# Packing several query groups into one relative-bias unit, and building the units piecewise during the opening phase

A Trainium2 kernel in Tile, reviewed for correctness before it was run.

## The reference

~~~python
import math
import jax, jax.numpy as jnp
from jax import lax
import numpy as np
D_MODEL = 2048
BATCH = 1
SEQ = 512
DEPTH = 2
D_MIX = D_MODEL
HEAD_DIM = 128
N_HEADS_A = 8
N_HEADS_B = 8
D_A = N_HEADS_A * HEAD_DIM
D_B = N_HEADS_B * HEAD_DIM
IDX_HEADS = 16
IDX_DIM = 64
TOPK_MAX = 256
Q_BLOCK = 128
RET_CHUNK = 128
N_BUCKETS = 32
MAX_EXACT = 16
MAX_DISTANCE = 128
ROPE_BASE = 10000.0
EPS = 1e-6
IN_SIZES = (D_A, HEAD_DIM, HEAD_DIM, D_A, IDX_HEADS * IDX_DIM, IDX_DIM, IDX_HEADS, D_B, D_B, D_B, D_B)
N_IN = 2 * D_A + 2 * HEAD_DIM + IDX_HEADS * IDX_DIM + IDX_DIM + IDX_HEADS + 4 * D_B
kernel_name = "hymba_dsa_retnet_hybrid"
def rmsnorm(x, g):
    xf = x.astype(jnp.float32)
    y = xf * lax.rsqrt(jnp.mean(xf * xf, axis=-1, keepdims=True) + EPS)
    return (y * g.astype(jnp.float32)).astype(x.dtype)
def head_groupnorm(x, g):
    xf = x.astype(jnp.float32)
    mu = jnp.mean(xf, axis=-1, keepdims=True)
    var = jnp.mean(jnp.square(xf - mu), axis=-1, keepdims=True)
    y = (xf - mu) * lax.rsqrt(var + EPS)
    B, S, H, D = x.shape
    return (y.reshape(B, S, H * D) * g.astype(jnp.float32)).astype(x.dtype)
def rotary(x, pos):
    half = x.shape[-1] // 2
    inv = ROPE_BASE ** (-jnp.arange(half, dtype=jnp.float32) / half)
    ang = pos.astype(jnp.float32)[..., None] * inv
    cos = jnp.cos(ang)[:, :, None, :]
    sin = jnp.sin(ang)[:, :, None, :]
    xf = x.astype(jnp.float32)
    x1, x2 = xf[..., :half], xf[..., half:]
    return jnp.concatenate([x1 * cos - x2 * sin, x1 * sin + x2 * cos], axis=-1).astype(x.dtype)
def t5_bucket(rel):
    rel = jnp.maximum(rel, 0)
    relf = jnp.maximum(rel, 1).astype(jnp.float32)
    large = MAX_EXACT + (jnp.log(relf / MAX_EXACT) / math.log(MAX_DISTANCE / MAX_EXACT)
                         * (N_BUCKETS - MAX_EXACT)).astype(jnp.int32)
    large = jnp.minimum(large, N_BUCKETS - 1)
    return jnp.where(rel < MAX_EXACT, rel, large)
def sparse_attention(q, k, v, q_idx, k_idx, w_idx, pos, rel_bias):
    B, S, H, Dh = q.shape
    n_blk = S // Q_BLOCK
    top_k = min(TOPK_MAX, S // 4)
    scale = HEAD_DIM ** -0.5
    key_pos = jnp.arange(S)
    def block(xs):
        qb, qib, wb, pb, start = xs
        t = start + jnp.arange(Q_BLOCK)
        dots = jnp.einsum('bqhd,bsd->bqhs', qib, k_idx).astype(jnp.float32)
        I = jnp.einsum('bqh,bqhs->bqs', wb.astype(jnp.float32), jax.nn.relu(dots))
        causal = key_pos[None, :] <= t[:, None]
        I = jnp.where(causal[None], I, -jnp.inf)
        _, sel = lax.top_k(I, top_k)
        valid = sel <= t[None, :, None]
        ks = jax.vmap(lambda kb, ib: kb[ib])(k, sel)
        vs = jax.vmap(lambda vb, ib: vb[ib])(v, sel)
        ps = jax.vmap(lambda pb_, ib: pb_[ib])(pos, sel)
        bias = rel_bias[t5_bucket(pb[:, :, None] - ps)]
        bias = jnp.moveaxis(bias, -1, 2).astype(jnp.float32)
        logits = jnp.einsum('bqhd,bqkd->bqhk', qb, ks).astype(jnp.float32) * scale + bias
        logits = jnp.where(valid[:, :, None, :], logits, -jnp.inf)
        p = jax.nn.softmax(logits, axis=-1).astype(v.dtype)
        return jnp.einsum('bqhk,bqkd->bqhd', p, vs)
    def to_blocks(a):
        return a.reshape((B, n_blk, Q_BLOCK) + a.shape[2:]).swapaxes(0, 1)
    xs = (to_blocks(q), to_blocks(q_idx), to_blocks(w_idx), to_blocks(pos),
          jnp.arange(n_blk) * Q_BLOCK)
    out = lax.map(block, xs)
    return out.swapaxes(0, 1).reshape(B, S, H, Dh)
def retention(q, k, v):
    B, S, H, D = q.shape
    C = RET_CHUNK
    nC = S // C
    log_g = jnp.log1p(-jnp.exp2(-5.0 - jnp.arange(H, dtype=jnp.float32)))
    i = jnp.arange(C, dtype=jnp.float32)
    diff = i[:, None] - i[None, :]
    dmask = jnp.where(diff >= 0, jnp.exp(log_g[:, None, None] * jnp.maximum(diff, 0.0)), 0.0)
    qc = q.astype(jnp.float32).reshape(B, nC, C, H, D)
    kc = k.astype(jnp.float32).reshape(B, nC, C, H, D)
    vc = v.astype(jnp.float32).reshape(B, nC, C, H, D)
    s_in = jnp.einsum('bnihd,bnjhd->bnhij', qc, kc) * dmask
    intra = jnp.einsum('bnhij,bnjhd->bnihd', s_in, vc)
    zeta = jnp.exp(log_g[None, :] * (C - 1.0 - i)[:, None])
    u = jnp.einsum('bnjhd,bnjhe->bnhde', kc * zeta[None, None, :, :, None], vc)
    g_chunk = jnp.exp(log_g * C)[None, :, None, None]
    def step(R, u_n):
        return g_chunk * R + u_n, R
    _, R_prev = lax.scan(step, jnp.zeros((B, H, D, D), jnp.float32), u.swapaxes(0, 1))
    R_prev = R_prev.swapaxes(0, 1)
    xi = jnp.exp(log_g[None, :] * (i + 1.0)[:, None])
    cross = jnp.einsum('bnihd,bnhde->bnihe', qc, R_prev) * xi[None, None, :, :, None]
    return (intra + cross).reshape(B, S, H, D)
def setup_inputs(seed: int = 0) -> dict:
    key = jax.random.key(seed)
    ks = jax.random.split(key, 12)
    f32 = jnp.float32
    x = jax.random.normal(ks[0], (BATCH, SEQ, D_MODEL), f32)
    c = jax.random.normal(ks[1], (BATCH, D_MODEL), f32)
    positions = jnp.broadcast_to(jnp.arange(SEQ, dtype=jnp.int32)[None, :], (BATCH, SEQ))
    rel_bias = 0.5 * jax.random.normal(ks[2], (N_BUCKETS, N_HEADS_A), f32)
    norm_gain = 1.0 + 0.05 * jax.random.normal(ks[3], (DEPTH, D_MODEL), f32)
    w_mod = 0.5 * D_MODEL ** -0.5 * jax.random.normal(ks[4], (DEPTH, D_MODEL, 3 * D_MODEL), f32)
    b_mod = 0.02 * jax.random.normal(ks[5], (DEPTH, 3 * D_MODEL), f32)
    w_in = D_MODEL ** -0.5 * jax.random.normal(ks[6], (DEPTH, D_MODEL, N_IN), f32)
    q_norm_gain = 1.0 + 0.05 * jax.random.normal(ks[7], (DEPTH, HEAD_DIM), f32)
    k_norm_gain = 1.0 + 0.05 * jax.random.normal(ks[8], (DEPTH, HEAD_DIM), f32)
    ret_norm_gain = 1.0 + 0.05 * jax.random.normal(ks[9], (DEPTH, D_B), f32)
    w_out = D_MIX ** -0.5 * jax.random.normal(ks[10], (DEPTH, D_MIX, D_MODEL), f32)
    return {"x": x, "c": c, "positions": positions, "rel_bias": rel_bias,
            "norm_gain": norm_gain, "w_mod": w_mod, "b_mod": b_mod, "w_in": w_in,
            "q_norm_gain": q_norm_gain, "k_norm_gain": k_norm_gain,
            "ret_norm_gain": ret_norm_gain, "w_out": w_out}
def reference(x, c, positions, rel_bias, norm_gain, w_mod, b_mod, w_in,
              q_norm_gain, k_norm_gain, ret_norm_gain, w_out):
    B, S, _ = x.shape
    split_points = [int(p) for p in np.cumsum(IN_SIZES)[:-1]]
    c_act = jax.nn.silu(c)
    for l in range(DEPTH):
        mod = c_act @ w_mod[l] + b_mod[l]
        shift, scale, gate = jnp.split(mod, 3, axis=-1)
        h = rmsnorm(x, norm_gain[l]) * (1.0 + scale[:, None, :]) + shift[:, None, :]
        proj = h @ w_in[l]
        q_a, k_a, v_a, g_a, q_i, k_i, w_i, q_b, k_b, v_b, g_b = jnp.split(proj, split_points, axis=-1)
        q_a = rmsnorm(q_a.reshape(B, S, N_HEADS_A, HEAD_DIM), q_norm_gain[l])
        k_a = rmsnorm(k_a, k_norm_gain[l])
        att = sparse_attention(q_a, k_a, v_a, q_i.reshape(B, S, IDX_HEADS, IDX_DIM), k_i, w_i,
                               positions, rel_bias)
        y_a = att.reshape(B, S, D_A) * jax.nn.silu(g_a)
        q_b = rotary(q_b.reshape(B, S, N_HEADS_B, HEAD_DIM), positions)
        k_b = rotary(k_b.reshape(B, S, N_HEADS_B, HEAD_DIM), positions) * (HEAD_DIM ** -0.5)
        ret = retention(q_b, k_b, v_b.reshape(B, S, N_HEADS_B, HEAD_DIM))
        y_b = head_groupnorm(ret, ret_norm_gain[l]).astype(x.dtype) * jax.nn.silu(g_b)
        y = jnp.concatenate([y_a, y_b], axis=-1) @ w_out[l]
        x = x + gate[:, None, :] * y
    return x
_drawn_inputs = setup_inputs
def setup_inputs(seed=0):
    import zlib
    import numpy as np
    out = dict(_drawn_inputs(seed))
    spreads = {}
    factors = {'rel_bias': 3.762,
     'norm_gain': 2.748,
     'b_mod': 2.718,
     'q_norm_gain': 8.0,
     'k_norm_gain': 8.0,
     'ret_norm_gain': 5.435}
    for name, (base, spread) in spreads.items():
        noise = np.random.default_rng([zlib.crc32(name.encode()), seed]).standard_normal(out[name].shape)
        drawn = base * np.exp(spread * noise) if base else spread * noise
        out[name] = __import__('jax').numpy.asarray(drawn.astype(out[name].dtype))
    for name, factor in factors.items():
        out[name] = (out[name] * factor).astype(out[name].dtype)
    return out
~~~

## The kernel before

This version passed the check below.

Parts that the change does not touch are left out, as marked.

~~~python
import math
from collections import deque
from contextlib import ExitStack
import numpy as np
import concourse.bass as bass
import concourse.tile as tile
from concourse import mybir
from concourse._compat import with_exitstack
F32 = mybir.dt.float32
F32R = mybir.dt.float32r
BF = mybir.dt.bfloat16
I32 = mybir.dt.int32
AF = mybir.ActivationFunctionType
OP = mybir.AluOpType
PSUM = bass.MemoryType.PSUM
DRAM = bass.MemoryType.DRAM
AX = mybir.AxisListType
P = 128
T = 512
NB = T // P
D = 2048
KT = D // P
DEPTH = 2
HA = 8
HB = 8
N_IN = 7504
QA, KA, VA, GA, QI, KI, WI, QB, KB, VB, GB = (
    0, 1024, 1152, 1280, 2304, 3328, 3392, 3408, 4432, 5456, 6480)
EPS = 1e-6
NEG = -1e30
REPL = -3e38
TOPK = 128
TI = T - TOPK
GBUFS = 28
QC = 256
W12, W11, W22, S3, S1, S2, S4 = range(7)
SEVEN = [("P1", W11, "B11"), ("P6", S2, "T2"), ("P7", S3, "T3"), ("P5", S1, "T1"),
         ("P2", W12, "B21"), ("P4", W22, "T4"), ("P3", S4, "B22")]
BUD = 4.0
MWBUFS = 2
MODN = [{"QA": 0.5, "GA": 1.0, "GB": 1.5, "OUT": 1.65}, {"QK": 0.5, "GA": 1.0}]
DEBUG = False
PLAN = [("S", 0, 0), ("E", 0, 0, 2, 0), ("S", 0, 1), ("E", 0, 0, 2, 1), ("E", 1, 0, 2),
# ... lines 44 to 46 left out
NE = 8
EARLY = [max(it[3] for it in PLAN if it[0] == "E" and it[1] == i) for i in range(NE)]
FREE = (2, 3, 4)
RMOD = 4.0
RBIAS, KBIAS = 6.0, 3
REST = [(0, 2, k) for k in range(16)] + [(1, q, k) for k in range(16) for q in (0, 1)] + [(1, 2, k) for k in range(16)]
HVA = 2
M0AHEAD = 4
MX0 = 2
WA, WS, WL = 24, 4, 8
C_ID, C_C, C_CAUS, C_INV, C_THR, C_BLK, C_ONE, C_END = 0, 128, 144, 272, 273, 274, 278, 406
C_BM, C_NG, C_RG, C_QG, C_KG, C_RB, C_RS, C_TOP, C_ALL = 406, 502, 534, 550, 552, 554, 562, 570, 571
def shape_constants():
# ... lines 60 to 69 left out
    cst[:, C_THR] = -np.tile((np.array(thr, np.float64) - 0.5).astype(np.float32), 4)
# ... lines 71 to 80 left out
def laid_out(host):
# ... lines 82 to 92 left out
    put(C_RB, np.tile(rel, (4, 1)).T)
    put(C_RS, np.tile(np.concatenate([np.zeros_like(rel[:1]), rel[:31]]), (4, 1)).T)
    put(C_TOP, np.tile(rel[31], 16)[None])
# ... lines 96 to 111 left out
def hybrid_trunk(ctx, tc, xt, positions, wmod, w_in, w_out, cst_d, dec_d, out):
    nc = tc.nc
    arena = ctx.enter_context(tc.tile_pool(name="arena", bufs=1))
    ring = ctx.enter_context(tc.tile_pool(name="ring", bufs=3))
    gen = ctx.enter_context(tc.tile_pool(name="gen", bufs=GBUFS))
    small = ctx.enter_context(tc.tile_pool(name="small", bufs=1))
    psum = ctx.enter_context(tc.tile_pool(name="psum", bufs=4, space=PSUM))
    dram = ctx.enter_context(tc.tile_pool(name="dram", bufs=1, space=DRAM))
# ... lines 120 to 127 left out
    def G(name, dt=F32):
        return gen.tile([P, T], dt, name=name, tag="g")
    def gen_mw(name, dt=F32):
        return gen.tile([P, D], dt, name=name, tag="mw", bufs=MWBUFS)
    def MW():
        return gen_mw("mw")
    def PX(name):
        return psum.tile([P, T], F32, name=name, tag="px")
    def A(i, name, dt=F32):
        return arena.tile([P, T], dt, name=name, tag=f"A{i}")
    def sm(name, n, tag=None, bufs=1, dt=F32):
        return small.tile([P, n], dt, name=name, tag=tag or name, bufs=bufs)
# ... lines 140 to 144 left out
    posi = gen.tile([P, T], I32, name="posi", tag="g")
# ... lines 146 to 155 left out
    xs_d = [xt.rearrange("(k p) t -> k p t", p=P), dram.tile([KT, P, T], F32, name="xs1")]
    bias_d = dram.tile([NB, P, HA, T], F32, name="bias_d")
# ... lines 158 to 164 left out
    MD = [sm(f"md{l}", 3 * KT) for l in range(DEPTH)]
    MB = [sm(f"mb{l}", 3 * KT) for l in range(DEPTH)]
# ... lines 167 to 204 left out
    def seven_load(t, g, ch):
        w, col = g.W, g.cols[0][0]
        row = 2 * ch * P * D + col
        for o, at, gap in ((0, QC, P * D - QC), (2 * QC, 0, P * D + QC)):
            dma(t[:, o:o + 2 * QC].rearrange("p (b c) -> p b c", c=QC),
                bass.AP(tensor=w.tensor, offset=w.offset + row + at, ap=[[D, P], [gap, 2], [1, QC]]))
    def seven_hi(i):
        if "sum" not in seven:
            seven["sum"] = sm("wsum", D, tag="cb")
        w, s = wf[i], seven["sum"][:, i % 2 * 1024:(i % 2 + 1) * 1024]
        h = ring.tile([P, 1024], F32R, name="wh", tag="wh")
# ... lines 216 to 228 left out
    def seven_lo(i):
        h, s, pieces = whl[i]
        lo = ring.tile([P, 1024], F32R, name="wl", tag="wl")
# ... lines 232 to 242 left out
    def load_chunk(i):
        g, ch = stream[i]
        t = G("wf") if i in FREE else ring.tile([P, 1024], F32, name="wf", tag="wf")
# ... lines 246 to 251 left out
        for c0, w in g.cols:
            src = g.W[(g.k0 + ch * g.kper) * P:(g.k0 + (ch + 1) * g.kper) * P, c0:c0 + w]
            dma(v[:, :, o:o + w], src.rearrange("(k p) n -> p k n", p=P))
            o += w
        wf[i] = t
    def split_hi(i):
# ... lines 258 to 262 left out
        h = G("wh", F32R) if i in FREE else ring.tile([P, 1024], F32R, name="wh", tag="wh")
        act(h[:, :n], wf[i][:, :n], AF.Copy)
        whl[i] = h
    def split_lo(i):
# ... lines 267 to 271 left out
        lo = G("wl", F32R) if i in FREE else ring.tile([P, 1024], F32R, name="wl", tag="wl")
        tt(lo[:, :n], wf.pop(i)[:, :n], f(whl[i][:, :n]), op=OP.subtract)
        whl[i] = (whl[i], lo)
    def ahead(nd, ns, nh=0):
        while st["dma"] < min(nd, len(stream)):
            load_chunk(st["dma"])
            st["dma"] += 1
        while st["hi"] < min(max(ns, nh), len(stream)):
            split_hi(st["hi"])
            st["hi"] += 1
            if st["split"] < ns:
                split_lo(st["split"])
                st["split"] += 1
        while st["split"] < min(ns, len(stream)):
            split_lo(st["split"])
            st["split"] += 1
    def step(budget=3.0, modn=2):
# ... lines 289 to 296 left out
        if whl:
            state["gate"] = f(whl[max(whl)][1][:, :1])
        while st["mod"] >= 1.0:
            st["mod"] -= 1.0
            next(modgen, None)
        if not last:
            fill(budget)
        g.by_ch.get(ch, chunk_mm)(i)
# ... lines 305 to 310 left out
    def chunk_mm(i, only=None, late=None):
        g, ch = stream[i]
        if g.ps is None:
            g.ps = [psum.tile([P, T], F32, name=f"pj{n}", tag=g.pool) for n in range(g.nt)]
        end = only is None or only == g.kper - 1
        last = end and ch == g.nch - 1
        wh, wl = whl.pop(i) if end else whl[i]
        for n in range(g.nt):
# ... lines 319 to 334 left out
            if last:
                if late is None:
                    g.evac(n, g.ps[n])
                else:
                    late.append((g.evac, n, g.ps[n]))
        if last:
            g.ps = None
    def mod_add(l, q, k, w, lo=0, hi=D):
# ... lines 343 to 346 left out
        if "gate" in state:
            nc.gpsimd.tensor_copy(a, state["gate"])
        nc.vector.tensor_tensor_reduce(w[:, lo:hi], w[:, lo:hi], cb[:, lo:hi], scale=ng(l, k, 1) if q == 1 else 1.0,
                                       scalar=init, op0=OP.mult, op1=OP.add, accum_out=a)
    def mod_end(l, a, n):
# ... lines 352 to 356 left out
    def mod0_loads(lim=None):
        while m0["load"] < len(steps0):
            n = m0["load"]
            b, lo, hi = steps0[n]
            done = steps0[m0["add"]][0] if m0["add"] < len(steps0) else 2 * KT
            if lim is not None and n >= lim or b >= done + M0AHEAD:
                break
            if lo == 0:
                keys = [("mw", m0["mw"] % MWBUFS)] + [("HP", j) for j in range(b // 4 + 1, KT // 2)]
                free = [k for k in keys if k not in m0_last or m0_last[k] < done - (b < 2 * KT - 4)]
                if not free:
                    break
                k = min(free, key=lambda k: m0_last.get(k, -1))
                if k[0] == "mw":
                    m0["mw"] += 1
                    m0_tile[b] = MW()
                else:
                    m0_tile[b] = arena.tile([P, D], F32, name="mw0", tag=f"HP{k[1]}")
                m0_last[k] = b
            dma(m0_tile[b][:, lo:hi], wmod[b][:, lo:hi])
            m0["load"] += 1
    def mod0_add():
# ... lines 379 to 381 left out
        mod_add(0, b % 2, b // 2, m0_tile[b], lo, hi)
        end = b % 2 == 1 and hi == D
        if end:
            mod_end(0, b - 1, 2)
# ... lines 386 to 388 left out
    def mod_rest():
        tiles = {}
        def load(j, lo):
            if j < len(REST):
                if lo == 0:
                    tiles[j] = MW()
                dma(tiles[j][:, lo:lo + D // 2], wmod[2 * KT + j][:, lo:lo + D // 2])
        for j in range(MWBUFS - 1):
            for lo in (0, D // 2):
                load(j, lo)
        for j, (l, q, k) in enumerate(REST):
            for lo in (0, D // 2):
                load(j + MWBUFS - 1, lo)
                mod_add(l, q, k, tiles[j], lo, lo + D // 2)
                if lo and k == KT - 1 and q:
                    mod_end(l, *((0, 2 * KT) if q == 1 else (2 * KT, KT)))
                yield
# ... lines 406 to 408 left out
    HP = {}
    def HLT(k, name):
        if k % 2 == 0:
            HP[k // 2] = arena.tile([P, 4 * T], F32R, name=name, tag=f"HP{k // 2}")
# ... lines 413 to 415 left out
    def make_h(l, k, xt, rstd, between=None):
        u = G("u")
        hh, hl = HLT(k, "h")
        for c, r in zip(HALF, rstd) if isinstance(rstd, list) else [(slice(0, T), rstd)]:
            stt(u[:, c], xt[:, c], mod_col(l, 1, k), r, op0=OP.mult, op1=OP.mult)
            act(hh[:, c], u[:, c], AF.Identity, bias=mod_col(l, 0, k))
        if between:
            between()
        for c in HALF if isinstance(rstd, list) else [slice(0, T)]:
            stt(hl[:, c], u[:, c], mod_col(l, 0, k), f(hh[:, c]), op0=OP.add, op1=OP.subtract)
        Hh[k], Hl[k] = hh, hl
# ... lines 427 to 431 left out
    YT = {}
    def put_seven(p, y0, y1):
        a, b = slice(0, QC), slice(QC, 2 * QC)
        hp = arena.tile([P, 4 * T], F32R, name="y", tag=f"HP{p}")
# ... lines 436 to 444 left out
        def put(keys, src, th, oh, tl, ol):
# ... lines 446 to 448 left out
            tt(lo, src, f(hi), op=OP.subtract)
            for j, key in enumerate(keys):
                c = slice(j * QC, (j + 1) * QC)
                names[key] = hi[:, c], lo[:, c]
# ... lines 453 to 468 left out
    def warm(n, on=None):
        if n:
            ps = PX("pw")
            if on is not None:
                mm(ps[:, P:P + 1], ones, on, start=True, stop=True)
            for _ in range(n):
                mm(ps[:, :P], wz, wz, start=True, stop=True)
    HALF = (slice(0, T // 2), slice(T // 2, T))
    def rstd_col(pss, n, then=None, tag="px"):
        r = sm("rcol", NB)
        nc.vector.tensor_reduce(r, pss[:, :n].rearrange("p (k j) -> p j k", j=NB), axis=AX.X, op=OP.add)
        act(r, r, AF.Sqrt, bias=eps, scale=1.0 / D)
        if then:
            then()
        nc.vector.reciprocal(r, r)
        state["prb"] = []
        for c in HALF:
            pb = psum.tile([P, T], F32, name="prb", tag=tag)[:, c]
            for j in range(2):
                n = c.start // P + j
                mm(pb[:, j * P:(j + 1) * P], r[:, n:n + 1].to_broadcast([P, P]), ident, start=True, stop=True)
            state["prb"].append(pb)
    def copy_rstd():
        state["rstd"] = G("rstd")
        for c, pb in zip(HALF, state.pop("prb")):
            act(state["rstd"][:, c], pb, AF.Copy)
    X = {}
    state = {}
    def load_x(k):
        X[k] = A(k, "xT")
        dma(X[k], xs_d[0][k])
    def row_sums(ps, q, col):
        for j in range(NB):
            mm(ps[:, col + j:col + j + 1], q[:, j * P:(j + 1) * P], ones[:, :1], start=True, stop=True)
        return col + NB
    def bcast_c(i):
        ps = PX("pc")
        for j in range(4):
            n = 4 * i + j
            mm(ps[:, j * P:(j + 1) * P], cs[:, n:n + 1].to_broadcast([P, P]), ident, start=True, stop=True)
        return ps
    def make_xr(k):
        if "prb" in state:
            for c, pb in zip(HALF, state["prb"]):
                tt(X[k][:, c], X[k][:, c], pb, op=OP.mult)
        else:
            tt(X[k], X[k], state["rstd"], op=OP.mult)
        return X[k]
    def make_h0(k, xr):
        hv = G("hv") if k < HVA else xr
        hh, hl = HLT(k, "h")
        act(hh, xr, AF.Identity, bias=mod_col(0, 0, k), scale=mod_col(0, 1, k))
        if k < HVA:
            ts(hv, xr, mod_col(0, 1, k), mod_col(0, 0, k), op0=OP.mult, op1=OP.add)
        else:
            act(hv, xr, AF.Identity, bias=mod_col(0, 0, k), scale=mod_col(0, 1, k))
        yield
        tt(hl, hv, f(hh), op=OP.subtract)
        Hh[k], Hl[k] = hh, hl
        yield
    def start():
        rot, bias = rot_tables(), bias_tables()
        for k in range(KT):
            load_x(k)
        dma(posi, bass.AP(tensor=positions.tensor, offset=positions.offset, ap=[[0, P], [1, T]]))
        mod0_loads(4)
        ahead(2, 0)
        mod0_loads(8)
        ahead(5, 0)
        warm(WA)
        act(cs, cst[:, C_C:C_C + KT], AF.Silu)
        act(sm("dummy", 1), cs[:, :1], AF.Sqrt, bias=eps, scale=0.0)
        bias_parts()
        pc = [bcast_c(i) for i in range(4)]
        def put_c(i):
            v = cb[:, i * T:(i + 1) * T]
            if i % 2:
                nc.vector.tensor_copy(v, pc[i])
            else:
                act(v, pc[i], AF.Copy)
        put_c(1)
        put_c(3)
        ind, pend = {}, []
        def get_ind(u):
            ind[u] = indicators(*UNITS[u])
        def begin(u):
            pend.append(unit_mm(*UNITS[u], ind[u]))
        def flush(n=0):
            while len(pend) > n:
                unit_end(*pend.pop(0))
        pss = psum.tile([P, T], F32, name="prs", tag="pj")
        ssq, col = G("ssq"), 0
        for k in range(KT):
            q = G("sq") if k else ssq
            act(q, X[k], AF.Square)
            if k in (3, 5):
                put_c(k - 3)
            if k % 3 == 0 and 0 < k < KT - 1:
                col = row_sums(pss, q, col)
                warm(WS if k < 12 else WL)
            elif k:
                tt(ssq, ssq, q, op=OP.add)
        col = row_sums(pss, ssq, col)
        act(onesr, ones, AF.Copy)
        mod0_add()
        rstd_col(pss, col, None, "pj")
        mod0_add()
        pos_tables()
        get_ind(0)
        ahead(3, 0, 1)
        mod0_add()
        mod0_add()
        begin(0)
        make_h(0, 0, X[0], state["prb"], lambda: ahead(3, 1))
        copy_rstd()
        ahead(3, 2)
        get_ind(1)
        flush()
        st.update(have=0, t=RMOD, tb=0.0, done=0)
        hgen, xr = {}, {}
        def get_xr(k):
            if k < KT and k not in xr:
                xr[k] = make_xr(k)
        def mod_step():
            if m0["add"] < len(steps0):
                b, lo, hi = steps0[m0["add"]]
                if b % 2 and hi == D:
                    get_xr(b // 2)
                k, end, size = mod0_add()
            else:
                end, size = False, 1
            for j in list(hgen):
                next(hgen.pop(j))
                st["have"] = j + 1
# ... lines 603 to 612 left out
        for i, only, kend, cost in WORK:
            while st["have"] < kend:
                if DEBUG:
                    print("forced", i, st["have"], kend)
                mod_step()
            if kend == 2 and len(ind) == NEU:
                flags.add("early")
                ahead(5, 4)
                for u in range(1, NEU):
                    begin(u)
                    flush(1)
                flush()
                ind.clear()
            end = only is None or only == stream[i][0].kper - 1
            ahead(max(st["done"] + 3, i + 1), max(st["done"] + 1, i + 1))
            chunk_mm(i, only, late)
            st["done"] += end
            ns = st["done"] + 1 if end else 0
            ahead(0, 0, st["done"] + 2 if end else 0)
            st["t"] += cost
            unit = False
            if st["have"] >= KBIAS:
                if "pos" not in flags:
                    flags.add("pos")
                    next(bias)
                    for l in range(DEPTH):
                        ts(gqk[l], cst[:, C_QG + l:C_QG + l + 1], cst[:, C_KG + l:C_KG + l + 1], P ** -0.5,
# ... lines 640 to 643 left out
            if unit:
                next(bias)
            ahead(ns + 3, ns)
            while st["t"] >= RMOD:
                st["t"] -= RMOD * mod_step()
            for ev, n, ps in late:
                ev(n, ps)
            late.clear()
            while stores and st["have"] > 1:
                stores.popleft()()
            if unit:
                next(bias)
        X.clear()
        st["i"] = NS
        while stores:
            stores.popleft()()
        def bias_rest():
            while ("idx", 0) not in flags:
                yield 0.0, False
            flags.discard("hold")
            yield from bias_tables()
        flags.add("hold")
        for _ in bias:
            pass
        spawn(rot)
# ... lines 669 to 676 left out
    def make_hh(k, hf):
        c = HALF[hf]
        if not hf:
            hp[k] = G("u")
            Hh[k], Hl[k] = HLT(k, "h")
        u = hp[k] if not hf else hp.pop(k)
        stt(u[:, c], X[k][:, c], mod_col(1, 1, k), state["prb"][hf], op0=OP.mult, op1=OP.mult)
        act(Hh[k][:, c], u[:, c], AF.Identity, bias=mod_col(1, 0, k))
        stt(Hl[k][:, c], u[:, c], mod_col(1, 0, k), f(Hh[k][:, c]), op0=OP.add, op1=OP.subtract)
    def s_halves(i):
        g = stream[i][0]
        w = [whl.pop(i + d) for d in range(3)]
        g.ps = [psum.tile([P, T], F32, name=f"pj{n}", tag=g.pool) for n in range(g.nt)]
        for hf in range(2):
            for d in range(3):
                for k in (2 * d, 2 * d + 1):
                    if hf or d:
                        make_hh(k, hf)
                for n in (2 * hf, 2 * hf + 1):
# ... lines 696 to 701 left out
        copy_rstd()
    tab = {}
    stores = deque()
    def rot_tables():
        pos = tab["pos"]
        ang, n, r = G("ang"), G("nn"), G("rr")
        ts(ang, pos, cst[:, C_INV:C_INV + 1], None, op0=OP.mult)
        magic = 12582912.0
        ts(n, ang, 1.0 / (2 * math.pi), magic, op0=OP.mult, op1=OP.add)
# ... lines 711 to 715 left out
        stt(r, n, -c1, ang, op0=OP.mult, op1=OP.add)
        yield 2.0, False
        stt(r, n, -c2, r, op0=OP.mult, op1=OP.add)
        stt(r, n, -c3, r, op0=OP.mult, op1=OP.add)
        lim = 3.1415925
        ts(ang, r, lim, -lim, op0=OP.min, op1=OP.max)
        sin = sm("sin", T)
        cos = sm("cos", T)
        act(sin[0:64], ang[0:64], AF.Sin, scale=-1.0)
        act(sin[64:128], ang[64:128], AF.Sin)
        yield 1.5, False
        ts(r, r, math.pi / 2, None, op0=OP.add)
        ts(n, r, math.pi, -2 * math.pi, op0=OP.is_gt, op1=OP.mult)
        tt(r, r, n, op=OP.add)
        ts(r, r, lim, -lim, op0=OP.min, op1=OP.max)
        act(cos, r, AF.Sin)
        tab["sin"], tab["cos"] = sin, cos
        flags.add("rot")
        yield 1.8, False
    def pos_tables():
        pos = G("pos")
        nc.gpsimd.tensor_copy(pos, posi)
        pt = sm("pt", P)
        p4 = pos.rearrange("p (m l) -> p l m", l=4)
        for tl in range(4):
            act(pt[32 * tl:32 * tl + 32, :], p4[32 * tl:32 * tl + 32, tl, :], AF.Identity,
                bias=cst[32 * tl:32 * tl + 32, C_THR:C_THR + 1], scale=1.0)
        tab.update(pos=pos, pt=pt)
    def bias_parts():
        top = sm("top", 1)
        ts(top, cst[:, C_TOP:C_TOP + 1], 0.5, None, op0=OP.mult)
        bd = sm("bd", 32)
        rb = sm("rb", HA)
        tt(rb, cst[:, C_RB:C_RB + HA], cst[:, C_RS:C_RS + HA], op=OP.subtract)
        for tl in range(4):
            ts(bd[:, tl * HA:(tl + 1) * HA], rb, cst[:, C_BLK + tl:C_BLK + tl + 1], 0.5,
               op0=OP.mult, op1=OP.mult)
        parts = []
        for i in range(3):
            b = sm(f"bd{i}", 32, dt=BF)
            nc.vector.tensor_copy(b, bd)
            if i < 2:
                tt(bd, bd, b, op=OP.subtract)
            parts.append(b)
        tab.update(top=top, parts=parts)
    UNITS = [(3, 0), (3, 1)]
    NEU = len(UNITS)
    UNITS += [(j, q) for j in range(NB) for q in range(8) if (j, q) not in UNITS]
    def indicators(j, q, tile_=None):
        w = P * (j + 1)
        ind = []
        for i in range(2):
            t = gen.tile([P, 2 * T], BF, name="ind", tag="g") if tile_ is None else tile_[:, 2 * T * i:2 * T * (i + 1)]
            for u in range(2):
                col = 32 * j + 4 * q + 2 * i + u
                v = t[:, u * T:u * T + w]
                act(v, tab["pos"][:, :w], AF.Sign, bias=tab["pt"][:, col:col + 1], scale=-1.0)
                ind.append(v)
        return ind
    def unit_mm(j, q, ind):
        w = P * (j + 1)
        ps = PX("pb")
        for i in range(3):
            for tau in (3, 0, 1, 2):
                mm(ps[32 * tau:32 * tau + 32, :w], tab["parts"][i], ind[tau],
                   start=i == 0, stop=i == 2, tile_position=(0, 32 * tau))
        return j, q, ps
    def unit_end(j, q, ps):
        w = P * (j + 1)
        bt = G("bt")
        act(bt[:, :w], ps[:, :w], AF.Identity, bias=tab["top"])
        def store():
            (dma if st["i"] else nc.gpsimd.dma_start)(out=bias_d[j].rearrange("(q r) h s -> q (r h) s", q=8)[q][:, :w], in_=bt[:, :w])
        stores.append(store)
    todo = deque(UNITS[NEU:])
    def bias_tables():
        def take(n):
            units = [todo.popleft() for _ in range(0 if "hold" in flags else min(n, len(todo)))]
            t = gen.tile([P, 8 * T], BF, name="ind", tag="mw", bufs=MWBUFS) if n > 1 and units else None
            return [(*u, indicators(*u, t and t[:, 4 * T * m:4 * T * (m + 1)])) for m, u in enumerate(units)]
        nxt = take(1)
        yield 0.0, False
        while nxt:
            now, nxt = nxt, []
            if not st["i"]:
                nxt = take(1)
            done = [unit_mm(*u) for u in reversed(now)]
            if not st["i"]:
                yield 0.0, False
            for u in done:
                unit_end(*u)
            if st["i"]:
                while stores:
                    stores.popleft()()
                nxt = nxt or take(2)
            yield 0.0, False
        if not todo:
            flags.add("bias")
    def layer(l):
        W_in, W_out = w_in[l], w_out[l]
        first = l == 0
        L = {}
        def evac_s(j, ps):
            if j == 0:
                L["VH"], L["VL"] = G("vah", F32R), G("val", F32R)
                L["KT"], L["KI2"] = G("ktok"), G("ki2")
                L["WI"] = sm("wi", NB * 16, bufs=1)
                L["ssk"] = sm("ssk", NB)
            s = slice(j * P, (j + 1) * P)
            act(L["KT"][:, s], ps[:, 0:P], AF.Copy)
            act(L["VH"][:, s], ps[:, P:2 * P], AF.Copy)
            nc.vector.tensor_copy(L["KI2"][:, j * P:j * P + 64], ps[:, 256:320])
            tt(L["VL"][:, s], ps[:, P:2 * P], f(L["VH"][:, s]), op=OP.subtract)
            nc.vector.tensor_copy(L["WI"][:, j * 16:(j + 1) * 16], ps[:, 320:336])
            nc.vector.tensor_copy(L["KI2"][:, j * P + 64:(j + 1) * P], L["KI2"][:, j * P:j * P + 64])
            if j == NB - 1:
                spawn(s_task())
        def s_task():
            ki2, kt, ssk = L["KI2"], L["KT"], L["ssk"]
            scr = G("scr")
            for j in range(NB):
                act(scr[:, :P], kt[:, j * P:(j + 1) * P], AF.Square, accum_out=ssk[:, j:j + 1])
            rk = sm("rk", NB)
            act(rk, ssk, AF.Sqrt, bias=eps, scale=1.0 / P)
            nc.vector.reciprocal(rk, rk)
            for j in range(NB):
                ts(kt[:, j * P:(j + 1) * P], kt[:, j * P:(j + 1) * P], rk[:, j:j + 1], None, op0=OP.mult)
            ps = PX("pki")
            for j in range(NB):
                transposed(ps[:, j * P:(j + 1) * P], ki2[:, j * P:(j + 1) * P], ident)
            L["KIH"], L["KIL"] = G("kih", F32R), G("kil", F32R)
            act(L["KIH"], ps, AF.Copy)
            tt(L["KIL"], ps, f(L["KIH"]), op=OP.subtract)
            acc = {}
            for j in range(1, NB):
                a = G("iacc")
                nc.gpsimd.memset(a[:, :j * P], 0.0)
                nc.gpsimd.tensor_copy(a[:, j * P:(j + 1) * P], caus)
                acc[j] = a
            L["acc"] = acc
            flags.add(("ki", l))
            yield 2.5, False
            ps = PX("pka")
            for j in range(NB):
                transposed(ps[:, j * P:(j + 1) * P], kt[:, j * P:(j + 1) * P], ident)
            L["KH"], L["KL"] = G("kh", F32R), G("kl", F32R)
            act(L["KH"], ps, AF.Copy, scale=gqk[l])
            stt(L["KL"], ps, gqk[l], f(L["KH"]), op0=OP.mult, op1=OP.subtract)
            flags.add(("ka", l))
            yield 0.6, False
        SAB = {}
# ... lines 867 to 880 left out
        def idx_task(nt):
            while ("ki", l) not in flags:
                yield 0.0, False
            sa, sb = SAB.pop(nt)
            for j in range(1, NB):
                w = P * (j + 1)
                jb = slice((j - 1) * P, j * P)
                pp = [PX("pdot"), PX("pdot")]
                for hd, s in enumerate((sa, sb)):
                    mm(pp[hd][:, :w], s[:, jb], L["KIH"][:, :w], start=True, stop=False)
                for hd, s in enumerate((sa, sb)):
                    mm(pp[hd][:, :w], s[:, jb], L["KIL"][:, :w], start=False, stop=True)
                a = L["acc"][j]
# ... lines 894 to 898 left out
                yield 2 * (w + 66) / 960, False
            done_idx.append(nt)
            if len(done_idx) == 8:
                flags.add(("idx", l))
                spawn(topk_task())
        def topk_task():
            L["mask"] = {0: caus}
            for j in range(1, NB):
                w = P * (j + 1)
                a = L["acc"][j]
# ... lines 909 to 914 left out
                L["mask"][j] = a
            flags.add(("mask", l))
            yield 0.3, False
        vc = {}
        def evac_vb(half):
            def ev(j, ps):
                m = sm("vm", 4, bufs=2 * NB)
                t = G("vc")
                for n in range(4):
# ... lines 924 to 927 left out
        def evac_qk(g):
            got = {}
            def ev(n, ps):
                if n == 0 and first:
                    need("rot")
                if n == 0 and g == 0:
                    need(("idx", l))
                b = A(2 * n, "rb_")
                t = A(8 + 2 * g + n, "ra_") if 2 * g + n < 8 else G("ra_")
                act(b[0:64], ps[64:128], AF.Copy)
                act(b[64:128], ps[0:64], AF.Copy)
                tt(t, ps, tab["cos"], op=OP.mult)
                got[n] = (b, t)
                if n == 3:
                    spawn(rot_task(g, got))
            return ev
        def rot_task(g, got):
            hl = {}
            for n in (0, 2, 1, 3):
                b, t = got.pop(n)
                tt(b, b, tab["sin"], op=OP.mult)
                tt(t, t, b, op=OP.add)
                hi = A(2 * n, "rh", F32R)
# ... lines 951 to 959 left out
        def ret_task(h, q, k):
            (qh, ql), (kh, kl) = q, k
            while h > 0 and ("sc", l, h - 1) not in flags:
                yield 0.0, False
            dk, dk2 = G("dec"), G("dec2")
            dma(dk, dec_d[h][:, :T])
            dma(dk2, dec_d[h][:, T:])
            vh, vl = G("vh", F32R), G("vl", F32R)
            o = (h % 4) * P
            for j in range(NB):
                v, m = vc[h // 4, j]
                v, m = v[:, o:o + P], m[:, h % 4:h % 4 + 1]
                act(vh[:, j * P:(j + 1) * P], v, AF.Identity, bias=m)
                stt(vl[:, j * P:(j + 1) * P], v, m, f(vh[:, j * P:(j + 1) * P]), op0=OP.add, op1=OP.subtract)
            yield 0.8, True
            S = {}
# ... lines 976 to 1001 left out
            S[2], S[3] = (a, 0), (a, 256)
            flags.add(("sc", l, h))
            yield 1.1, False
            ps = PX("pret")
            for j in range(NB):
                (sh, sl), o = S[j]
                n = max(T - j * P, 256)
# ... lines 1009 to 1011 left out
                mm(dst, vh[:, vb], sl[:, o:o + n], start=False, stop=False)
                mm(dst, vl[:, vb], sh[:, o:o + n], start=False, stop=j == NB - 1)
            sq = G("rsq")
            act(sq, ps, AF.Square)
# ... lines 1016 to 1024 left out
            mm(ps, onesr, sql, start=False, stop=True)
            act(sq, ps, AF.Sqrt, bias=eps, scale=1.0 / P)
            r = G("rinv")
            nc.vector.reciprocal(r, sq)
            yield 4.3, False
            stt(y, y, cst[:, C_RG + HB * l + h:C_RG + HB * l + h + 1], r, op0=OP.mult, op1=OP.mult)
            Y[8 + h] = y
            flags.add(("ret", l, h))
            yield 0.6, False
        Y = {}
        def evac_qa(g):
            got = {}
            def ev(j, ps):
                if j == 0:
                    need(("sc", l, HB - 1))
                    got["ss"] = sm("ssq4", 4 * NB, bufs=2)
                q = got[j] = G("qtok")
                act(q, ps, AF.Copy)
                scr = G("qsq")
                for n in range(4):
                    act(scr[:, :P], ps[:, n * P:(n + 1) * P], AF.Square,
                        accum_out=got["ss"][:, 4 * j + n:4 * j + n + 1])
                if j == NB - 1:
                    spawn(rq_task(g, got))
            return ev
        def rq_task(g, got):
            rq = got["ss"]
            act(rq, rq, AF.Sqrt, bias=eps, scale=1.0 / P)
            nc.vector.reciprocal(rq, rq)
            for j in range(NB):
                q3 = got[j].rearrange("p (h d) -> p h d", d=P)
                tt(q3, q3, rq[:, 4 * j:4 * j + 4].unsqueeze(2).to_broadcast([P, 4, P]), op=OP.mult)
            yield 2.4, False
            while ("mask", l) not in flags or "bias" not in flags:
                yield 0.0, False
            for n in range(4):
                h = 4 * g + n
                ps = PX("pqt")
                for j in range(NB):
                    transposed(ps[:, j * P:(j + 1) * P], got[j][:, n * P:(n + 1) * P], ident)
                qh = A(h, "qh", F32R)
# ... lines 1066 to 1073 left out
        def att_task(h, qh, ql):
            bt = {}
            for key, js in (("a", (0, 1)), ("b", (2,)), ("c", (3,))):
                t = G("bias")
                o = 0
                for j in js:
                    w = P * (j + 1)
                    dma(t[:, o:o + w], bias_d[j][:, h, :w])
                    bt[j] = (t, o)
                    o += w
            yield 0.0, False
            while h > 0 and ("att1", l, h - 1) not in flags:
                yield 0.0, False
            Lt = {}
# ... lines 1088 to 1094 left out
            def soft(j, ps, o):
                t, bo = bt[j]
                w = P * (j + 1)
                v = t[:, bo:bo + w]
                mx, su = sm("mx", 1, bufs=6), sm("su", 1, bufs=6)
                tt(v, ps[:, o:o + w], v, op=OP.add)
                nc.vector.tensor_tensor_reduce(v, v, L["mask"][j][:, :w], scale=1.0, scalar=-3e38,
                                               op0=OP.add, op1=OP.max, accum_out=mx)
                ts(mx, mx, -1.0, None, op0=OP.mult)
                act(v, v, AF.Exp, bias=mx, accum_out=su)
                nc.vector.reciprocal(su, su)
                Lt[j] = (v, su)
# ... lines 1107 to 1117 left out
            soft(3, ps, 0)
            flags.add(("att1", l, h))
            for j in range(NB):
                v, su = Lt[j]
                ts(v, v, su, None, op0=OP.mult)
# ... lines 1123 to 1127 left out
            PT = {}
            for n, parts in enumerate((((0, 0), (0, 1)), ((0, 2), (0, 3)), ((1, 2), (1, 3)), ((2, 2), (2, 3)), ((1, 1), (3, 3)))):
                ps = PX("ptr")
                hi, lo = G("pth", F32R), G("ptl", F32R)
                for m, (kt_, j) in enumerate(parts):
                    PT[kt_, j] = (hi, lo, 2 * P * m)
                    for e in range(2):
# ... lines 1135 to 1170 left out
        def seven_chunk(i):
            g, ch = stream[i]
            if g.ps is None:
                g.ps = {}
                for n, (prod, _, _) in enumerate(SEVEN):
                    t = psum.tile([P, T], F32, name="p7", tag="px" if n < 4 else "pj")
                    own = g.end and prod == "P3"
                    u = psum.tile([P, T], F32, name="p7", tag="pj") if own else t
# ... lines 1179 to 1294 left out
        def out_halves(i):
# ... lines 1296 to 1299 left out
            for hf, c in enumerate(HALF):
                q = [G("sq") for _ in range(2)]
                for n in range(4):
                    k = KT - 4 + n
                    ps = psum.tile([P, T], F32, name="po", tag=("px", "pj")[hf])[:, :nh]
# ... lines 1305 to 1335 left out
        S = Group(W_in, [(KA, 256), (KI, 80)], 2, "tok", 4, hact, evac_s, pre=None if first else pre_l1, name="S")
# ... lines 1337 to 1421 left out
    WORK = []
# ... lines 1423 to 1434 left out
_INS = ["x", "c", "positions", "rel_bias", "norm_gain", "w_mod", "b_mod", "w_in",
        "q_norm_gain", "k_norm_gain", "ret_norm_gain", "w_out"]
def kernel(**inputs):
# ... lines 1438 to 1441 left out
    for name, a in laid_out({n: np.ascontiguousarray(inputs[n]) for n in _INS}).items():
        arrays[f"in_{name}_dram"] = a
        args.append(nc.dram_tensor(f"in_{name}_dram", a.shape, mybir.dt.from_np(a.dtype),
                                   kind="ExternalInput").ap())
    args.append(nc.dram_tensor("out_0_dram", (D, T), F32, kind="ExternalOutput").ap())
# ... lines 1447 to 1451 left out
~~~

## The change

The relative-position bias tables are built in units of four Sign indicators, one set of small matmuls, one evacuation and a store to `bias_d`. The change packs units with short rows together, four query groups for block 0 and two for block 1, so that each PSUM bank and evacuation covers 512 columns. In the opening phase the indicators of a packed unit are made one query group at a time, keeping the earlier pace, while the finished unit waits in `ready` for its matmuls. After the opening phase whole units are taken two at a time, as before.

~~~diff
--- before.py
+++ after.py
@@ -549,9 +549,9 @@
         put_c(1)
         put_c(3)
         ind, pend = {}, []
         def get_ind(u):
-            ind[u] = indicators(*UNITS[u])
+            ind[u] = indicators(*UNITS[u], list(ind_tiles()), [0])
         def begin(u):
             pend.append(unit_mm(*UNITS[u], ind[u]))
         def flush(n=0):
             while len(pend) > n:
@@ -757,58 +757,79 @@
             if i < 2:
                 tt(bd, bd, b, op=OP.subtract)
             parts.append(b)
         tab.update(top=top, parts=parts)
-    UNITS = [(3, 0), (3, 1)]
+    UNITS = [(3, (0,)), (3, (1,))]
     NEU = len(UNITS)
-    UNITS += [(j, q) for j in range(NB) for q in range(8) if (j, q) not in UNITS]
-    def indicators(j, q, tile_=None):
-        w = P * (j + 1)
-        ind = []
+    UNITS += [(j, tuple(range(q, q + n))) for j, n in ((0, 4), (1, 2), (2, 1), (3, 1)) for q in range(0, 8, n)
+              if (j, (q,)) not in UNITS]
+    def ind_tiles(tile_=None):
         for i in range(2):
             t = gen.tile([P, 2 * T], BF, name="ind", tag="g") if tile_ is None else tile_[:, 2 * T * i:2 * T * (i + 1)]
             for u in range(2):
-                col = 32 * j + 4 * q + 2 * i + u
-                v = t[:, u * T:u * T + w]
-                act(v, tab["pos"][:, :w], AF.Sign, bias=tab["pt"][:, col:col + 1], scale=-1.0)
-                ind.append(v)
+                yield t[:, u * T:(u + 1) * T]
+    def indicators(j, qs, ind, ms):
+        w = P * (j + 1)
+        for m in ms:
+            for tau, v in enumerate(ind):
+                col = 32 * j + 4 * qs[m] + tau
+                act(v[:, m * w:(m + 1) * w], tab["pos"][:, :w], AF.Sign, bias=tab["pt"][:, col:col + 1], scale=-1.0)
         return ind
-    def unit_mm(j, q, ind):
-        w = P * (j + 1)
+    def unit_mm(j, qs, ind):
+        w = P * (j + 1) * len(qs)
         ps = PX("pb")
         for i in range(3):
             for tau in (3, 0, 1, 2):
-                mm(ps[32 * tau:32 * tau + 32, :w], tab["parts"][i], ind[tau],
+                mm(ps[32 * tau:32 * tau + 32, :w], tab["parts"][i], ind[tau][:, :w],
                    start=i == 0, stop=i == 2, tile_position=(0, 32 * tau))
-        return j, q, ps
-    def unit_end(j, q, ps):
+        return j, qs, ps
+    def unit_end(j, qs, ps):
         w = P * (j + 1)
         bt = G("bt")
-        act(bt[:, :w], ps[:, :w], AF.Identity, bias=tab["top"])
-        def store():
-            (dma if st["i"] else nc.gpsimd.dma_start)(out=bias_d[j].rearrange("(q r) h s -> q (r h) s", q=8)[q][:, :w], in_=bt[:, :w])
-        stores.append(store)
+        act(bt[:, :w * len(qs)], ps[:, :w * len(qs)], AF.Identity, bias=tab["top"])
+        def store(m, q):
+            (dma if st["i"] else nc.gpsimd.dma_start)(out=bias_d[j].rearrange("(q r) h s -> q (r h) s", q=8)[q][:, :w],
+                                                      in_=bt[:, m * w:(m + 1) * w])
+        for m, q in enumerate(qs):
+            stores.append(lambda m=m, q=q: store(m, q))
     todo = deque(UNITS[NEU:])
     def bias_tables():
         def take(n):
-            units = [todo.popleft() for _ in range(0 if "hold" in flags else min(n, len(todo)))]
+            units = [todo.popleft() for _ in range(min(n, len(todo)))]
             t = gen.tile([P, 8 * T], BF, name="ind", tag="mw", bufs=MWBUFS) if n > 1 and units else None
-            return [(*u, indicators(*u, t and t[:, 4 * T * m:4 * T * (m + 1)])) for m, u in enumerate(units)]
-        nxt = take(1)
+            return [(j, qs, indicators(j, qs, list(ind_tiles(t and t[:, 4 * T * m:4 * T * (m + 1)])), range(len(qs))))
+                    for m, (j, qs) in enumerate(units)]
+        ready, made, ind = None, 0, None
+        def piece():
+            nonlocal ready, made, ind
+            if not todo or "hold" in flags and not made:
+                return
+            j, qs = todo[0]
+            ind = ind if made else list(ind_tiles())
+            indicators(j, qs, ind, [made])
+            made += 1
+            if made == len(qs):
+                todo.popleft()
+                ready, made = (j, qs, ind), 0
+        if not st["i"]:
+            piece()
         yield 0.0, False
+        while not st["i"] and (ready or made or todo and "hold" not in flags):
+            now, ready = ready, None
+            piece()
+            done = now and unit_mm(*now)
+            yield 0.0, False
+            if done:
+                unit_end(*done)
+            yield 0.0, False
+        nxt = take(1) if st["i"] else []
         while nxt:
             now, nxt = nxt, []
-            if not st["i"]:
-                nxt = take(1)
-            done = [unit_mm(*u) for u in reversed(now)]
-            if not st["i"]:
-                yield 0.0, False
-            for u in done:
+            for u in [unit_mm(*u) for u in reversed(now)]:
                 unit_end(*u)
-            if st["i"]:
-                while stores:
-                    stores.popleft()()
-                nxt = nxt or take(2)
+            while stores:
+                stores.popleft()()
+            nxt = take(2)
             yield 0.0, False
         if not todo:
             flags.add("bias")
     def layer(l):
~~~

## The check

The check is the build for the chip, then a run in the instruction-level simulator with its race detector on. The run must end, and the outputs must be finite and agree with the reference within bounds. The ways it can end:

A. it passes
B. a data race: two accesses to the same memory (SBUF, PSUM or DRAM) that nothing orders, a PSUM bank conflict among them
C. a semaphore race: a wait that different increments can meet, or an increment or clear that is not ordered with a wait and can change what the wait sees
D. deadlock or hang: instructions wait on each other for ever, whether the build finds the cycle, the simulator stops, or the run times out
E. NaN or inf turns up in an output or on the way
F. wrong values: finite, but they differ from the reference by more than the check allows
G. a read of memory that was never written or still holds another tile's data, or an access out of bounds
H. the build refuses the kernel: no space, an operand or instruction that the hardware rules do not allow, or a check of the builder such as low-precision accumulation
I. the chip stops the program with an error

## The review, before the run

**Shapes and indices.** The packed widths are 4×128, 2×256, 384 and 512 columns. All fit one PSUM bank, one `bt` tile and one `[:, u*T:(u+1)*T]` indicator slice. The column `32 * j + 4 * qs[m] + tau` equals the old `4*q + 2*i + u`. Units of block 3 with q = 0 and 1 are still excluded by `(j, (q,)) not in UNITS`. Safe.

**Matmuls.** Each tau owns one 32-partition quadrant, with `start=i == 0` and `stop=i == 2`. `ind[tau][:, :w]` is fully written once all pieces of a unit exist. Safe.

**Stores.** `lambda m=m, q=q` binds per store, and `bt` and `w` belong to the call. The row slice of `bias_d` is unchanged, and Tile orders its writes before the reads in `att_task`. Safe.

**Slots.** At most two indicator sets are live, four `g` tiles, as before. The `mw` tile is 8·T bf16, the same 8 KiB as D fp32. No cycle is visible: indicators need only `pos` and `pt`, and the matmuls that free them need no later tile.

**Generator pace.** The first `next(bias)` makes one piece, and each `unit` makes two `next` calls and one more piece. There are 8+8+8+6 = 30 pieces, matching the 30 old units, so early exhaustion is no likelier than before.

**Handover to the later phase: the least trusted place.** `start()` runs `st["i"] = NS` first, then `flags.add("hold")` and `for _ in bias: pass`.

In the old generator the prepared unit sat in `nxt`. The drain re-entered `while nxt`, ran `unit_mm` and `unit_end`, stored it, and stopped because `take` honoured "hold".

The new generator resumes from its last yield at `while not st["i"] and (ready or made or ...)`. NS counts stream chunks already consumed, so it should be nonzero. The condition is then false at once, whatever `ready` and `made` hold. The next line is `nxt = take(1) if st["i"] else []`, and nothing after it looks at `ready`.

- If `made` is nonzero, the partial unit is still at `todo[0]`. It is taken again in full, so this only wastes work.
- If `ready` is set, `piece()` has already executed `todo.popleft()`. No matmul and no store are ever traced for that unit.
- `take` no longer tests "hold", so the drain emits all remaining units, empties `todo` and adds the "bias" flag. `bias_rest` finds nothing, so the lost unit is never recovered.

**Is `ready` set at that moment?** Let p be the pieces made, one plus the number of `unit` trips. `ready` is set at the end of a trip for p = 4, 8, 10, 12, 14, 16 and every p from 17 up, because blocks 2 and 3 have one piece per unit.

The work table is not shown. With RMOD 4.0 over roughly 30 remaining modulation blocks, the total cost can only be guessed. After the KBIAS wait, at RBIAS 6.0, a guess is about 14 to 18 trips, so p is about 15 to 19. Only p = 15 in that range escapes.

**Consequence.** A lost unit leaves 16 rows (block 2 or 3) or 32 rows (block 1) of `bias_d[j]` unwritten for all eight heads. `dma(t[:, o:o + w], bias_d[j][:, h, :w])` reads all 128 partitions, so it fetches unwritten DRAM, which the simulator holds as NaN. `tt(v, ps[:, o:o + w], v, op=OP.add)` then feeds NaN into the max, the Exp and the output. Tile is unlikely to object at build time, because other rows of the DRAM tile have writers.

The report could name either the NaN or the unwritten read. NaN is the likelier form, since the simulator holds this unwritten DRAM as NaN. A pass needs p to land on a value with a partial unit pending.

Chances: A 24, B 2, C 1, D 4, E 42, F 6, G 19, H 2, I 0.

Forecast: E.

## The result

The version produced NaN or inf.

~~~text
NonfiniteError: bias_d_84 has 6144 nan elements, 12.5%
~~~

## The repair

A later version passed the same check. Against the failing version:

~~~diff
--- before.py
+++ after.py
@@ -804,30 +804,33 @@
             if not todo or "hold" in flags and not made:
                 return
             j, qs = todo[0]
             ind = ind if made else list(ind_tiles())
             indicators(j, qs, ind, [made])
             made += 1
             if made == len(qs):
                 todo.popleft()
                 ready, made = (j, qs, ind), 0
-        if not st["i"]:
+        early = not st["i"]
+        if early:
             piece()
         yield 0.0, False
-        while not st["i"] and (ready or made or todo and "hold" not in flags):
+        while early and (ready or made or todo and "hold" not in flags):
             now, ready = ready, None
             piece()
             done = now and unit_mm(*now)
             yield 0.0, False
             if done:
                 unit_end(*done)
+            while st["i"] and stores:
+                stores.popleft()()
             yield 0.0, False
-        nxt = take(1) if st["i"] else []
+        nxt = [] if early else take(1)
         while nxt:
             now, nxt = nxt, []
             for u in [unit_mm(*u) for u in reversed(now)]:
                 unit_end(*u)
             while stores:
                 stores.popleft()()
             nxt = take(2)
             yield 0.0, False
         if not todo:
~~~

## Which parts matter

Each of these was run through the same check:

- only the part of the repair at lines 813 to 816 (from `if not st["i"]:`) of the failing version: passed the check

## Why

The fault is a finished unit that the generator drops when the opening phase hands over.

In the new `bias_tables`, `piece()` removes a unit from the queue as soon as its indicators are complete: `todo.popleft()` and then `ready, made = (j, qs, ind), 0`. From then on only the variable `ready` holds it as work still to do. Its matmuls and store are traced only if the loop makes another trip and runs `now, ready = ready, None`.

Each trip of the early loop yields twice, and each `unit` trip in `start()` calls `next(bias)` twice. The generator therefore rests at the second yield, just before the loop condition. `start()` then executes `st["i"] = NS`, later `flags.add("hold")`, then `for _ in bias: pass`. The resumed generator tests `while not st["i"] and (ready or made or ...)`. `not st["i"]` is now false, so `ready` is never looked at again. `nxt = take(1) if st["i"] else []` continues from `todo`, which no longer contains the unit. All later units are emitted, the "bias" flag is set, and nothing traces the lost one.

The message identifies the block of the lost unit. 6144 elements are 12.5% of 49152, and 49152 = 128 × 384. That is the view in `dma(t[:, o:o + w], bias_d[j][:, h, :w])` with j = 2, where w = 384. The NaN part is 6144 / 384 = 16 rows, which is exactly one query group of the `"(q r) h s -> q (r h) s", q=8` layout. One block 2 unit is missing. A lost block 3 unit would leave 16 × 512 = 8192 elements of 65536, and a lost block 1 unit 32 rows of 256.

Pieces run in the order 8 for block 0, 8 for block 1, 8 for block 2, 6 for block 3. `ready` therefore held a block 2 unit after 17 to 24 pieces, one from the first `next(bias)` and 16 to 23 from `unit` trips. The DMA source itself held NaN, so the tool stopped at `bias_d`, before the softmax.

The repair takes `early = not st["i"]` once, before the first yield, and tests `while early and (...)`. After the handover, that loop still runs until `ready` and `made` are both empty. "hold" stops `piece()` from starting a new unit but lets a partial one finish. The pending unit gets its matmuls, evacuation and store. This part alone, lines 813 to 816, passed the check. It cures the loss, since the missing rows are now computed and stored.

The other two edits are not needed to pass. With only the first part, `nxt = take(1) if st["i"] else []` emits the remaining units in the drain, and that loop's `while stores:` also issues the recovered store. In the full repair, `nxt = [] if early else take(1)` leaves the remaining units to `bias_rest`, as the version before the change did. The new `while st["i"] and stores:` issues the recovered store at once. By the code it would matter if `todo` were already empty at the handover, because no later loop here would then flush `stores`. That case was not run, and neither was either of these edits alone.

The evidence does not settle which query group of block 2 was lost, the exact number of trips, or which head's load met the NaN first. Every head's view of block 2 lacks the same rows.

## On a chip

It would do harm on a chip too: by the code, 16 query rows of block 2 would take whatever `bias_d` already held in DRAM as their bias, for every head, with nothing to raise an error. What unwritten DRAM holds on a chip is not shown, so the result could be finite but wrong rather than NaN.

## The review in hindsight

The review was right in cause and in letter. The deciding step was to follow the generator across the handover: "The condition is then false at once, whatever `ready` and `made` hold", joined with the remark that `piece()` had already executed `todo.popleft()`. It also separated the partial unit, which is still at the head of `todo`, from the finished one, which is lost.

The estimate of 15 to 19 pieces rested on a work table that is left out. The message narrows the count to 17 to 24, and the two ranges overlap at 17 to 19. The predicted 16 missing rows for a block 2 unit match 6144 of 49152.

One small point differs. The review followed the NaN through the add, the max and the Exp to the output, whereas the tool named `bias_d` itself. The letter is the same.

## What to carry to other kernels

When a generator or staged pipeline takes an item off a queue before finishing it, list every variable that can hold the item at each yield, and check that each exit path drains them. A loop condition that reads shared state can change between two yields, so evaluate it with the value it will have at the resume, not at the start. When a tool reports a count and a percentage of bad elements, divide them back into a view's shape. Here that gave the block and the number of missing rows.
